# A change to a kernel

A Trainium2 kernel in raw Bass. Each change is traced through the code before it is run; then its result is given, and at the end why.

## The inputs

From the reference program:

~~~python
D_MODEL = 1024
BATCH = 1
SEQ = 1024
DEPTH = 2
N_MIXERS = 2
N_LAYERS_A = (DEPTH + 1) // 2
N_LAYERS_B = DEPTH // 2
CHUNK = 64
EPS = 1e-6
GDN_HEADS = 8
GDN_DK = 128
GDN_DV = 128
GDN_CONV = 4
GDN_QK = GDN_HEADS * GDN_DK
GDN_V = GDN_HEADS * GDN_DV
GDN_QKV = 2 * GDN_QK + GDN_V
GDN_IN = 2 * GDN_QK + 2 * GDN_V + 2 * GDN_HEADS
GLA_HEADS = 4
GLA_DK = D_MODEL // 2 // GLA_HEADS
GLA_DV = D_MODEL // GLA_HEADS
GLA_GATE_RANK = 16
GLA_TAU = 16.0
GLA_K = GLA_HEADS * GLA_DK
GLA_V = GLA_HEADS * GLA_DV
GLA_IN = 2 * GLA_K + 2 * GLA_V + GLA_GATE_RANK
D_FF = 2816
FFN_CONV = 3
kernel_name = "hybrid_gdn_gla_convglu_sandwich"
_drawn_inputs = setup_inputs
def setup_inputs(seed: int = 0) -> dict:
    key = jax.random.key(seed)
    ks = jax.random.split(key, 20)
    f32 = jnp.float32
    nrm = lambda k, shape, scale: jax.random.normal(k, shape, f32) * scale
    gain = lambda k, shape: 1.0 + 0.05 * jax.random.normal(k, shape, f32)
    dt = jnp.exp(jax.random.uniform(ks[4], (N_LAYERS_A, GDN_HEADS), f32,
                                    np.log(1e-3), np.log(1e-1)))
    return {
        "x": jax.random.normal(ks[0], (BATCH, SEQ, D_MODEL), f32),
        "gdn_w_in": nrm(ks[1], (N_LAYERS_A, D_MODEL, GDN_IN), D_MODEL ** -0.5),
        "gdn_conv_w": nrm(ks[2], (N_LAYERS_A, GDN_CONV, GDN_QKV), GDN_CONV ** -0.5),
        "gdn_a_log": jnp.log(jax.random.uniform(ks[3], (N_LAYERS_A, GDN_HEADS), f32, 1.0, 16.0)),
        "gdn_dt_bias": dt + jnp.log(-jnp.expm1(-dt)),
        "gdn_o_norm": gain(ks[5], (N_LAYERS_A, GDN_DV)),
        "gdn_w_out": nrm(ks[6], (N_LAYERS_A, GDN_V, D_MODEL), GDN_V ** -0.5),
        "gla_w_in": nrm(ks[7], (N_LAYERS_B, D_MODEL, GLA_IN), D_MODEL ** -0.5),
        "gla_w_gate_up": nrm(ks[8], (N_LAYERS_B, GLA_GATE_RANK, GLA_K), GLA_GATE_RANK ** -0.5),
        "gla_gate_bias": nrm(ks[9], (N_LAYERS_B, GLA_K), 0.1),
        "gla_o_norm": gain(ks[10], (N_LAYERS_B, GLA_DV)),
        "gla_w_out": nrm(ks[11], (N_LAYERS_B, GLA_V, D_MODEL), GLA_V ** -0.5),
        "mix_pre_norm": gain(ks[12], (DEPTH, D_MODEL)),
        "mix_post_norm": gain(ks[13], (DEPTH, D_MODEL)),
        "ffn_pre_norm": gain(ks[14], (DEPTH, D_MODEL)),
        "ffn_post_norm": gain(ks[15], (DEPTH, D_MODEL)),
        "ffn_w_up": nrm(ks[16], (DEPTH, D_MODEL, 2 * D_FF), D_MODEL ** -0.5),
        "ffn_conv_w": nrm(ks[17], (DEPTH, FFN_CONV, 2 * D_FF), FFN_CONV ** -0.5),
        "ffn_w_down": nrm(ks[18], (DEPTH, D_FF, D_MODEL), D_FF ** -0.5),
    }
def setup_inputs(seed=0):
    import zlib
    import numpy as np
    out = dict(_drawn_inputs(seed))
    spreads = {}
    factors = {}
    for name, (base, spread) in spreads.items():
        noise = np.random.default_rng([zlib.crc32(name.encode()), seed]).standard_normal(out[name].shape)
        drawn = base * np.exp(spread * noise) if base else spread * noise
        out[name] = __import__('jax').numpy.asarray(drawn.astype(out[name].dtype))
    for name, factor in factors.items():
        out[name] = (out[name] * factor).astype(out[name].dtype)
    return out
~~~

## The kernel

This version passes the check below. Parts that the changes do not touch are left out, as marked.

~~~python
import math
from contextlib import ExitStack
import concourse.bass as bass
from concourse import mybir
P = 128
T = 1024
D = 1024
KT = D // P
NT = T // P
HALF = 512
EPS = 1e-6
F32 = mybir.dt.float32
# ... lines 13 to 22 left out
RING = 3
def buffers(nc, ctx, home=None):
    def sb(name, shape, dt=F32):
        made = ctx.enter_context(nc.sbuf_tensor(name, shape, dt))
        if home is not None:
            home[made.name] = nc.sbuf_base - 4 * math.prod(shape[1:])
        return made
# ... lines 30 to 35 stand in the diff
        made.append(ctx.enter_context(nc.semaphore(tag + name)))
        return made[-1]
    def clear():
        engines = (nc.gpsimd, nc.sync, nc.scalar, nc.vector, nc.tensor)
        for n, s in enumerate(made):
            engines[n % len(engines)].sem_clear(s)
        nc.all_engine_barrier()
    ctx.callback(clear)
    return sem
def product3(pe, out, w_hi, w_lo, x_hi, x_lo, first, last):
# ... lines 46 to 58 stand in the diff
    h_lo = [sb(f"{n_}hlo{i}", [P, T], F32R) for i in range(PAIR)]
# ... lines 60 to 68 stand in the diff
    s_silu = sem("gate_activated")
    s_h = sem("hidden_made")
    s_hhi = sem("hidden_high")
    s_hlo = sem("hidden_low")
    s_bank = sem("down_bank_full")
    s_free = sem("down_bank_free")
    def slot(c):
        return c % RING
    def turn(g, c):
        return 2 * g + c // RING
    def first_pair(g):
        return (0, 1) if isinstance(g, int) and g == 0 else (-2, -1)
# ... lines 81 to 85 left out
    def sync(sp):
        def load(g, c, source):
            if not (isinstance(g, int) and 6 * g + c < RING):
                sp.wait_ge(s_lo, 6 * g + c - RING + 1)
            sp.dma_start(raw[slot(c)][:, :], source.rearrange("a p f -> p (a f)")) \
                .then_inc(s_raw[slot(c)], 16)
        def up(g, c, j, value):
            load(g, c, w_up[layer, bass.ds(g * PAIR + j + value * FT, 1), :, :])
        def down(g, c, j):
# ... lines 95 to 101 stand in the diff
                down(g, 1, 1)
            up(g, 2, 1, 0)
            up(g, 3, 1, 1)
        sp.dma_start(taps[:, :, :], conv_w[layer]).then_inc(s_taps, 16)
        groups(sp, body, lambda g: (down(g, -2, 0), down(g, -1, 1)))
    def gpsimd(pool):
        def split(g, c):
            pool.wait_ge(s_hi, 6 * g + c + 1)
            k = slot(c)
# ... lines 111 to 117 stand in the diff
        def high(g, c):
            act.wait_ge(s_raw[slot(c)], 16 * turn(g, c) + 16)
            if isinstance(g, int):
                if c >= RING:
                    act.wait_ge(s_up, c - RING + 1)
            elif c in (3, 4):
                act.wait_ge(s_bank, 2 * NT * g)
            else:
                act.wait_ge(s_up, 4 * g + (0, 1, 2, None, None, 3)[c])
            act.activation(w_hi[slot(c)][:, :], raw[slot(c)][:, :], ACT.Copy).then_inc(s_hi, 1)
        def silu(g, j):
            act.wait_ge(s_conv, 4 * g + 2 * j + 1)
            act.activation(gate[:, :], gate[:, :], ACT.Silu).then_inc(s_silu, 1)
        def hidden_high(g, j):
            act.wait_ge(s_h, 2 * g + j + 1)
# ... lines 133 to 139 stand in the diff
            if not first:
                high(g, 0)
                hidden_high(g - 1, 1)
            high(g, 3 if first else 1)
            silu(g, 0)
            if first:
                high(g, 4)
                hidden_high(g, 0)
            else:
                high(g, 2)
                high(g, 3)
                hidden_high(g, 0)
                high(g, 4)
            high(g, 5)
            silu(g, 1)
        high(0, 2)
        groups(act, body, lambda g: hidden_high(g - 1, 1))
    def add_down(dve, g, start, stop):
        for b in range(start, stop):
            dve.wait_ge(s_bank, 2 * NT * g + b + 1)
            part = acc[:, b // 2, (b % 2) * HALF:(b % 2 + 1) * HALF]
            dve.tensor_tensor(part, down_ps[b % 4][:, :], part, ALU.add).then_inc(s_free, 1)
    def add_tile(dve, c, s):
        for half in range(2):
            dve.wait_ge(s_bank, 2 * NT * (GROUPS - 1) + 2 * c + half + 1)
            part = acc[:, bass.ds(c, 1), half * HALF:(half + 1) * HALF].rearrange("p a d -> p (a d)")
            dve.tensor_tensor(part, down_ps[2 * s + half][:, :], part, ALU.add).then_inc(s_free, 1)
    def vector(dve):
# ... lines 168 to 197 left out
        dve.drain().then_inc(s_free, 4)
# ... lines 199 to 211 left out
    def down_bank(pe, g, c, b):
        pe.wait_ge(s_free, 2 * NT * g + b + 1)
        rows = slice(b // 2 * P, (b // 2 + 1) * P)
        cols = slice((b % 2) * HALF, (b % 2 + 1) * HALF)
        for j in range(PAIR):
            s = slot(c + j)
            last = product3(pe, down_ps[b % 4][:, :], h_hi[j][:, rows], h_lo[j][:, rows],
                            w_hi[s][:, cols], w_lo[s][:, cols], j == 0, j == PAIR - 1)
# ... lines 220 to 222 left out
            down_bank(pe, GROUPS - 1, -2, b)
    def tensor(pe):
        def up(g, c, k):
            pe.wait_ge(s_lo, 6 * g + c + 1)
# ... lines 227 to 233 stand in the diff
                    last = product3(pe, up_ps[k % 2][:, cols], w_hi[s][:, f], w_lo[s][:, f],
                                    x_hi[:, kt, cols], x_lo[:, kt, cols], kt == 0, kt == KT - 1)
            last.then_inc(s_up, 1)
        def down_ready(g, c):
            pe.wait_ge(s_lo, 6 * g + 6 + c + 2)
            pe.wait_ge(s_hlo, 2 * g + 2)
        def body(g):
            c = first_pair(g)
            up(g, c[0], 0)
            up(g, c[1], 1)
            if not isinstance(g, int):
# ... lines 245 to 247 left out
            up(g, 2, 2)
            up(g, 3, 3)
        groups(pe, body, lambda g: down_ready(g - 1, -2))
    return dict(sync=sync, gpsimd=gpsimd, scalar=scalar, vector=vector, tensor=tensor, down_tile=down_tile,
                add_tile=add_tile, added=s_free, added_before=4 + 2 * NT * (GROUPS - 1),
                turned=[p[:, :].rearrange("p (k t) -> p k t", k=KT) for p in up_ps], squares=gate)
def token_pass(nc, tag, consts, x_in, x_out, post_gain, pre_gain, x_hi, x_lo, acc=None, lead=None,
               mixed=None, w_out=None):
    ident, eps = consts["ident"], consts["eps"]
    ctx = ExitStack()
    with ctx:
        sb, ps = buffers(nc, ctx)
        n_ = tag + "_"
        sem = semaphores(nc, ctx, n_)
        def ring(name, shape, dt=F32, n=2):
# ... lines 263 to 267 left out
        turned = lead["turned"] if lead else [ps(f"{n_}turned{i}", [P, KT, P]) for i in range(2)]
# ... lines 269 to 272 left out
        s_post = sem("m_normed")
# ... lines 274 to 278 left out
        s_free = sem("turned_free")
        if w_out is not None:
            w_raw = ring("wraw", [P, D], n=4)
            w_hi = sb(n_ + "whi", [P, KT, D], F32R)
            w_lo = sb(n_ + "wlo", [P, KT, D], F32R)
# ... lines 284 to 287 left out
            s_wraw = [sem(f"w_raw{i}") for i in range(4)]
            s_whi = sem("w_high")
# ... lines 290 to 320 left out
        def ahead(i, s):
            return not isinstance(i, int) or 2 <= 2 * i + s < NT - 1
        @block.sync
        def _(sp):
# ... lines 325 to 339 left out
            if w_out is not None:
                load_mixed(0, 0)
                sp.dma_start(w_raw[0][:, :], w_out[0]).then_inc(s_wraw[0], 16)
                load_mixed(1, 1)
                for kt in range(1, KT):
                    if kt >= 4:
                        sp.wait_ge(s_wlo[kt % 2], kt // 2 - 1)
                    sp.dma_start(w_raw[kt % 4][:, :], w_out[kt]).then_inc(s_wraw[kt % 4], 16)
            load_x(0, 0)
            if post_gain is not None:
                sp.dma_start(post[:, :], post_gain.partition_broadcast(P)).then_inc(s_gain, 16)
            load_x(1, 1)
            if pre_gain is not None:
                sp.dma_start(pre[:, :], pre_gain.partition_broadcast(P)).then_inc(s_gain, 16)
# ... lines 354 to 366 left out
        def _(act):
            def mixed_high(i, s):
# ... lines 369 to 371 left out
                act.activation(o_hi[s][:, :, :], o_raw[s][:, :, :], ACT.Copy).then_inc(s_ohi, 1)
            def m_deviation(i, s):
                if w_out is not None:
                    act.wait_ge(s_m, i * 2 + s + 1)
                if lead:
                    act.wait_ge(lead["added"], lead["added_before"] + 2 * (i * 2 + s + 1))
                if not first(i):
                    act.wait_ge(s_post, i * 2 + s - 1)
# ... lines 380 to 394 left out
            if w_out is not None:
                mixed_high(0, 0)
                for kt in range(KT):
                    act.wait_ge(s_wraw[kt % 4], 16 * (kt // 4 + 1))
                    act.activation(w_hi[:, kt, :], w_raw[kt % 4][:, :], ACT.Copy).then_inc(s_whi, 1)
# ... lines 400 to 417 left out
        def split_weight(engine, kt):
            engine.wait_ge(s_whi, kt + 1)
            engine.tensor_tensor(w_lo[:, kt, :], w_raw[kt % 4][:, :], w_hi[:, kt, :].bitcast(F32),
                                 ALU.subtract).then_inc(s_wlo[kt % 2], 1)
        def mixed_low(engine, i, s):
            engine.wait_ge(s_ohi, i * 2 + s + 1)
            engine.tensor_tensor(o_lo[s][:, :, :], o_raw[s][:, :, :], o_hi[s][:, :, :].bitcast(F32),
                                 ALU.subtract).then_inc(s_olo, 1)
        @block.gpsimd
        def _(pool):
# ... lines 428 to 440 left out
        def _(dve):
            def step(i, s, lags):
                if lead and 0 in lags and not (isinstance(i, int) and 2 * i + s >= NT - 1):
                    lead["add_tile"](dve, i * 2 + s + 1, 1 - s)
                if post_gain is not None and 0 in lags:
# ... lines 446 to 450 left out
                    dve.scalar_tensor_tensor(out=xn[s][:, :], in0=m_of(i * 2 + s, s), scalar=rms[s][:, 0:1],
                                             in1=post[:, :], op0=ALU.mult, op1=ALU.mult).then_inc(s_post, 1)
# ... lines 453 to 464 left out
                if 2 in lags:
                    at = bass.ds((i * 2 + s - 2) * P, P)
                    dve.wait_ge(s_xhi, i * 2 + s - 1)
                    dve.tensor_tensor(x_lo[:, :, at], turned[s][:, :, :], x_hi[:, :, at].bitcast(F32),
                                      ALU.subtract).then_inc(s_free, 1)
# ... lines 470 to 477 left out
            dve.wait_ge(s_gain, 16 * ((post_gain is not None) + (pre_gain is not None)))
            dve.drain().then_inc(s_free, 2)
            steps(dve, step)
        @block.tensor
        def _(pe):
# ... lines 483 to 496 left out
            def step(i, s, lags):
                if w_out is not None and 0 in lags and not first(i):
                    pe.wait_ge(s_olo, i * 2 + s + 1)
                    pe.wait_ge(s_post, i * 2 + s - 1)
# ... lines 501 to 506 left out
                if pre_gain is not None and 2 in lags:
                    pe.wait_ge(s_xs, i * 2 + s - 1)
                    pe.wait_ge(s_free, i * 2 + s - 1)
# ... lines 510 to 519 left out
def constants(nc, ctx):
    sb, _ = buffers(nc, ctx)
# ... lines 522 to 552 left out
def first_pass(nc, consts, x_in, pre_gain, x_hi, x_lo):
    ident, eps = consts["ident"], consts["eps"]
    ctx = ExitStack()
    with ctx:
        sb, ps = buffers(nc, ctx)
        sem = semaphores(nc, ctx, "first_")
        RINGS = 4
# ... lines 560 to 564 left out
        turned = [ps(f"first_turned{i}", [P, KT, P]) for i in range(RINGS)]
# ... lines 566 to 569 left out
        s_turn, s_hi, s_lo = sem("x_turned"), sem("x_high"), sem("x_low")
        block = ctx.enter_context(nc.Block())
        @block.sync
        def _(sp):
            for c in range(NT):
                sp.dma_start(xt[c][:, :], x_in[c]).then_inc(s_x[c], 16)
                if c == 0:
                    sp.dma_start(pre[:, :], pre_gain.partition_broadcast(P)).then_inc(s_gain, 16)
        @block.gpsimd
        def _(pool):
# ... lines 580 to 583 left out
        def _(act):
# ... lines 585 to 592 left out
            def high(c):
                act.wait_ge(s_turn, c + 1)
                act.activation(x_hi[:, :, c * P:(c + 1) * P], turned[c % RINGS][:, :, :], ACT.Copy).then_inc(s_hi, 1)
# ... lines 596 to 602 left out
        def _(dve):
# ... lines 604 to 613 left out
            def low(c):
                at = slice(c * P, (c + 1) * P)
                dve.wait_ge(s_hi, c + 1)
                dve.tensor_tensor(x_lo[:, :, at], turned[c % RINGS][:, :, :], x_hi[:, :, at].bitcast(F32),
                                  ALU.subtract).then_inc(s_lo, 1)
# ... lines 619 to 625 left out
        def _(pe):
            for c in range(NT):
                pe.wait_ge(s_xs, c + 1)
                if c >= RINGS:
                    pe.wait_ge(s_lo, c - RINGS + 1)
# ... lines 631 to 634 left out
GDN_HEADS = 8
# ... lines 636 to 641 left out
SLOTS = 2
def token_logits(pe, out, x_hi, x_lo, w_hi, w_lo):
    for half in range(2):
        t = slice(half * HALF, (half + 1) * HALF)
        for kt in range(KT):
            last = product3(pe, out[:, t], w_hi[:, kt, :], w_lo[:, kt, :], x_hi[:, kt, t], x_lo[:, kt, t],
                            kt == 0, kt == KT - 1)
    return last
def wide(column, n=P):
# ... lines 651 to 662 stand in the diff
    post, pre = rows[6:8]
    s_wraw = [sem(f"out_w_raw{n}") for n in range(KT)]
    s_whi, s_wlo = sem("out_w_high"), sem("out_w_low")
    s_oraw = [sem(f"mixed_arrived{n}") for n in range(NT)]
# ... lines 667 to 672 left out
    s_mstd, s_post, s_xn = sem("m_deviation"), sem("m_normed"), sem("x_updated")
    s_xstd, s_xs, s_turn, s_xhi, s_free = (sem(x) for x in ("x_deviation", "x_normed", "x_turned", "x_high",
                                                            "turned_free"))
    def tokens(t):
        return slice(t * P, (t + 1) * P)
    def halves(half):
        return slice(half * HALF, (half + 1) * HALF)
    def m_ps(t):
        if t < E:
            return (late_ps, *(x.rearrange("p k t -> p (k t)") for x in turned[::-1]))[t % 3]
        return part_ps if (t - E) % 2 == 0 else late_ps
    def m_of(t):
        return acc[t] if t < E else m_ps(t)[:, :]
    class Sync:
        @staticmethod
        def weight(sp, kt):
            sp.dma_start(w_raw[kt][:, :], w_out[kt]).then_inc(s_wraw[kt], 16)
        @staticmethod
        def mixed_tile(sp, t):
            sp.dma_start(x_raw[:, 0:early, tokens(t)],
                         mixed[0:early, :, tokens(t)].rearrange("k p t -> p k t")).then_inc(s_oraw[t], 16)
        @staticmethod
        def load_x(sp, t):
            sp.dma_start(xt[t % 2], x_in[t]).then_inc(s_xin[t % 2], 16)
        @staticmethod
        def passes(sp):
# ... lines 699 to 704 stand in the diff
                    sp.dma_start(x_out[t - 1], xn[(t - 1) % 2]).then_inc(s_xout[(t - 1) % 2], 16)
                if t + 1 < NT:
                    Sync.load_x(sp, t + 1)
            sp.wait_ge(s_xn, NT)
            sp.dma_start(x_out[NT - 1], xn[(NT - 1) % 2]).then_inc(s_xout[(NT - 1) % 2], 16)
            for n in range(2):
                sp.wait_ge(s_xout[n], 16 * (NT // 2))
    class Scalar:
        @staticmethod
        def weight(act, kt):
            act.wait_ge(s_wraw[kt], 16)
            act.activation(w_hi[kt][:, :], w_raw[kt][:, :], ACT.Copy).then_inc(s_whi, 1)
        @staticmethod
        def mixed_tile(act, t):
            act.wait_ge(s_oraw[t], 16)
            act.activation(x_hi[:, 0:early, tokens(t)], x_raw[:, 0:early, tokens(t)], ACT.Copy) \
                .then_inc(s_ohi, 1)
        @staticmethod
        def keep(act, t, half):
            act.wait_ge(s_part, 2 * t + half + 1)
            act.activation(acc[t][:, halves(half)], part_ps[:, halves(half)], ACT.Copy).then_inc(s_kept, 1)
        @staticmethod
        def last_high(act, source, kt, half):
            act.activation(x_hi[:, kt, halves(half)], source[:, halves(half)], ACT.Copy).then_inc(s_lhi, 1)
        @staticmethod
        def passes(act):
# ... lines 731 to 745 left out
            def x_high(t):
                act.wait_ge(s_turn, t + 1)
                act.activation(x_hi[:, :, tokens(t)], turned[t % 2], ACT.Copy).then_inc(s_xhi, 1)
            for t in range(NT + 2):
                if t <= E:
                    m_deviation(t)
                if 0 <= t - 1 < NT:
                    x_deviation(t - 1)
                if t >= 2:
# ... lines 755 to 760 stand in the diff
            pool.wait_ge(s_whi, kt + 1)
            pool.tensor_tensor(w_lo[kt][:, :], w_raw[kt][:, :], w_hi[kt][:, :].bitcast(F32), ALU.subtract) \
                .then_inc(s_wlo, 1)
        @staticmethod
        def mixed_tile(pool, t):
            pool.wait_ge(s_ohi, t + 1)
            lo, raw, hi = (x[:, 0:early, tokens(t)] for x in (x_lo, x_raw, x_hi))
            pool.tensor_tensor(lo, raw, hi.bitcast(F32), ALU.subtract).then_inc(s_olo, 1)
    class Vector:
        @staticmethod
        def last_low(dve, source, kt, half, count):
            dve.wait_ge(s_lhi, count)
            dve.tensor_tensor(x_lo[:, kt, halves(half)], source[:, halves(half)],
                              x_hi[:, kt, halves(half)].bitcast(F32), ALU.subtract).then_inc(s_llo, 1)
        @staticmethod
        def passes(dve):
# ... lines 777 to 781 left out
            def m_normed(t):
# ... lines 783 to 785 left out
                dve.scalar_tensor_tensor(out=xn[t % 2], in0=m_of(t), scalar=rms[:, t:t + 1], in1=post,
                                         op0=ALU.mult, op1=ALU.mult).then_inc(s_post, 1)
# ... lines 788 to 796 left out
            def x_low(t):
                dve.wait_ge(s_xhi, t + 1)
                dve.tensor_tensor(x_lo[:, :, tokens(t)], turned[t % 2], x_hi[:, :, tokens(t)].bitcast(F32),
                                  ALU.subtract).then_inc(s_free, 1)
# ... lines 801 to 814 left out
    class Tensor:
# ... lines 816 to 840 left out
        def passes(pe):
            def turn(t):
                pe.wait_ge(s_xs, t + 1)
                if t >= 2:
                    pe.wait_ge(s_free, t - 1)
# ... lines 846 to 856 left out
            for t in range(E + 1, NT):
# ... lines 858 to 860 left out
                else:
                    pe.wait_ge(s_post, t - 1)
                for half in range(2):
                    for kt in range(early):
                        Tensor.product(pe, m_ps(t), t, half, kt, kt == 0, False)
                        if kt == early // 2 and turned_tiles <= t - 2:
# ... lines 867 to 877 stand in the diff
        home = {}
        sb, ps = buffers(nc, ctx, home)
        sem = semaphores(nc, ctx, "g_")
        H = GDN_HEADS
        raw = [sb(f"g_raw{i}", [P, D]) for i in range(SLOTS)]
        w_hi = [sb(f"g_whi{i}", [P, D], F32R) for i in range(SLOTS)]
        w_lo = [sb(f"g_wlo{i}", [P, D], F32R) for i in range(SLOTS)]
# ... lines 885 to 890 left out
        kt = chunks("kt")
# ... lines 892 to 928 left out
        scratch = [sb(f"g_{x}", [P, 2 * NT]) for x in ("ss", "std", "rms")]
# ... lines 930 to 932 left out
        lane_a = sb("g_lanea", [P, 2 * BLOCK8])
        lane_x = sb("g_lanex", [P, 2 * BLOCK8])
        lane_y = sb("g_laney", [P, B * B // 4])
        back = [sb(f"g_back{i}", [P, 2, NT, 2 * B]) for i in range(2)]
        in_half = sb("g_inhalf", [P, 2])
        in_quarter = sb("g_inquarter", [P, 4])
        pa = ps("g_pa", [P, T])
        pm = ps("g_pm", [P, T])
        pt = ps("g_pt", [P, 2 * T])
        logitsT_ps = pt[0:2 * H, 0:T]
        logits_ps = pt[:, T:T + NT * 2 * H].rearrange("p (c n) -> p c n", c=NT)
        b_logits = logits_ps[:, :, 0:H].rearrange("p c h -> p h c")
        a_logits = logits_ps[:, :, H:2 * H].rearrange("p c h -> p h c")
        cum_ps, total_ps = (pt[:, T + HALF + i * H * NT:T + HALF + (i + 1) * H * NT] for i in range(2))
        cumT_ps = pt[0:H * NT, T + 2 * P:T + 3 * P]
        def by_chunk(x, at=0):
            return x[:, at:at + T].rearrange("p (c t) -> p c t", c=NT)
        s_raw = [sem(f"w_raw{i}") for i in range(SLOTS)]
        s_hi, s_lo = sem("w_high"), sem("w_low")
# ... lines 952 to 968 left out
        s_near, s_back, s_first = sem("near_blocks_copied"), sem("near_inverse_turned"), sem("near_inverse_spread")
# ... lines 970 to 985 left out
        homes = ((raw[0], w_hi[0]), (w_lo[0], columns), (u[1], first), (firstT, from_start), (u[0], raw[1]),
                 (w_hi[1], w_lo[1]), (cT, aT), (kT, qT))
        out_lo = [placed(nc, f"g_outlo{n}", [P, D], F32R, home[lo.name]) for n, (lo, _) in enumerate(homes)]
        out_raw = [placed(nc, f"g_outraw{n}", [P, D], F32, home[lo.name]) for n, (lo, _) in enumerate(homes)]
        out_hi = [placed(nc, f"g_outhi{n}", [P, D], F32R, home[hi.name]) for n, (_, hi) in enumerate(homes)]
        kept = [vT[:, :], flat(kt), flat(decay), flat(kb)]
        rows = [flat(x) for x in (invT, vb, wTn, m1, inv, on, kn, qdT)]
# ... lines 993 to 999 stand in the diff
        def final(h):
            return isinstance(h, int) and h == H - 1
        def slot(k):
# ... lines 1003 to 1007 left out
        block = ctx.enter_context(nc.Block())
# ... lines 1009 to 1015 left out
        def _(sp):
            sp.dma_start(gate_raw[:, :, :], w_gates).then_inc(s_gw, 16)
            def load(h, k):
                s = slot(k)
                sp.dma_start(raw[s][:, :], w_in[bass.ds(4 * h + k + 1, 1), :, :].rearrange("a p f -> p (a f)")) \
                    .then_inc(s_raw[s], 16)
# ... lines 1022 to 1029 left out
            sp.dma_start(taps[:, :, :], conv_w).then_inc(s_taps, 16)
            sp.dma_start(gain[:, :], o_gain).then_inc(s_taps, 16)
            def load_columns(h):
                if not peeled(h):
                    sp.wait_ge(s_dx, 2 * h)
                sp.dma_start(columns[:, :], cum_rows[bass.ds(h, 1), :].partition_broadcast(P)).then_inc(s_col, 16)
            sp.wait_ge(s_cumT, 1)
            sp.dma_start(cum_rows.rearrange("h (c t) -> (h c) t", c=NT), cumT[:, :]).then_inc(s_rows, 16)
            sp.wait_ge(s_rows, 16)
            load_columns(0)
            def body(h):
                for k in (1, 2) if final(h) else (1, 2, 3, 4):
                    sp.wait_ge(s_lo, begun(h, k - SLOTS))
# ... lines 1043 to 1047 left out
            def after(h):
# ... lines 1049 to 1059 left out
                SyncTail.mixed_tile(sp, 1)
                sp.wait_ge(s_g, H)
                SyncTail.weight(sp, 7)
                for t in range(2, NT):
# ... lines 1064 to 1069 stand in the diff
        def _(pool):
            for i in range(2):
                pool.memset(u[i][:, 0:pad], 0.0)
            pool.memset(lane_x[:, :], 0.0)
# ... lines 1074 to 1076 left out
            def split(h, k):
                pool.wait_ge(s_hi, begun(h, k))
                s = slot(k)
                pool.tensor_tensor(w_lo[s][:, :], raw[s][:, :], w_hi[s][:, :].bitcast(F32), ALU.subtract) \
                    .then_inc(s_lo, 1)
# ... lines 1082 to 1096 left out
            def spread(h, i):
                pool.wait_ge(s_back, 2 * h + i + 1)
                pool.tensor_tensor((first, firstT)[i][:, :, :].rearrange("p c (q x) -> p c q x", q=4),
                                   back[i][:, 0, :, :].unsqueeze(2).to_broadcast([P, NT, 4, 2 * B]),
                                   in_quarter[:, :].unsqueeze(1).unsqueeze(3).to_broadcast([P, NT, 4, 2 * B]),
                                   ALU.mult).then_inc(s_first, 1)
# ... lines 1103 to 1125 left out
            def after(h):
                for kt_ in range(1, 5):
                    PoolTail.weight(pool, kt_)
                PoolTail.mixed_tile(pool, 0)
                PoolTail.weight(pool, 5)
                PoolTail.weight(pool, 6)
                PoolTail.mixed_tile(pool, 1)
# ... lines 1133 to 1138 stand in the diff
            def high(h, k):
                s = slot(k)
                act.wait_ge(s_raw[s], 16 * (2 * h + (k + 1) // 2) + 16)
                if not (peeled(h) and k < 1):
                    act.wait_ge(s_a, halves(h, k - SLOTS, 1))
                act.activation(w_hi[s][:, :], raw[s][:, :], ACT.Copy).then_inc(s_hi, 1)
            def evict(h, k, half):
                cols = slice(half * HALF, (half + 1) * HALF)
# ... lines 1147 to 1149 left out
                if k == 3 or (final(h) and k == 2):
                    if half == 0 and not peeled(h):
                        act.wait_ge(s_ost, 16 * h)
                    act.activation(zc[:, cols], pa[:, cols], ACT.Silu).then_inc(s_u, 1)
# ... lines 1154 to 1170 left out
            def key_squares(h):
# ... lines 1172 to 1177 left out
                act.activation(kt[:, :, :], by_chunk(pm), ACT.Copy).then_inc(s_kc, 1)
# ... lines 1179 to 1190 left out
            def scan(h, projects, scans):
# ... lines 1192 to 1198 left out
                for n in range(NT):
                    if scans:
                        act.wait_ge(s_vnp, 8 * (h - 1) + n + 1)
                        act.activation(vn[n % 2][:, :], pt[:, T:T + P], ACT.Copy).then_inc(s_vn, 1)
# ... lines 1203 to 1210 left out
            def output_copy(h):
                act.wait_ge(s_kdp, 8 * h + 8)
                act.activation(on[:, :, :], by_chunk(pt), ACT.Copy).then_inc(s_oc, 1)
# ... lines 1214 to 1225 left out
            def m1_copies(h, n):
                for a in range(2):
# ... lines 1228 to 1233 left out
                    act.activation(out, psum, ACT.Copy).then_inc(s_m1, 1)
# ... lines 1235 to 1239 left out
            def prepare(h):
# ... lines 1241 to 1270 left out
                act.activation(wTn[:, :, :], by_chunk(pm), ACT.Copy, scale=-1.0).then_inc(s_wn, 1)
# ... lines 1272 to 1290 left out
            act.activation(gate_hi[:, :, :], gate_raw[:, :, :], ACT.Copy).then_inc(s_gwhi, 1)
# ... lines 1292 to 1324 left out
        def _(dve):
# ... lines 1326 to 1421 left out
            def near_joined(h, second):
# ... lines 1423 to 1426 left out
                def rows(m):
# ... lines 1428 to 1439 left out
            def near_back(h):
# ... lines 1441 to 1446 left out
                if not peeled(h):
                    dve.wait_ge(s_first, 2 * h)
# ... lines 1449 to 1486 left out
            def join(h, n):
                for a in range(2):
# ... lines 1489 to 1492 left out
                    if n == J - 1:
                        low, high = slice(0, P // 2), slice(P // 2, P)
                        dve.tensor_tensor(invT[low, part, high], invT[low, part, high], x[low, 1, :, high],
                                          ALU.subtract).then_inc(s_t, 1)
# ... lines 1497 to 1499 left out
                    dve.tensor_tensor(invT[:, part, :], wasT[:, part, :], x[:, 1], ALU.subtract).then_inc(s_t, 1)
# ... lines 1501 to 1533 left out
            def make_gates():
                dve.wait_ge(s_gwhi, 1)
                dve.tensor_tensor(gate_lo[:, :, :], gate_raw[:, :, :], gate_hi[:, :, :].bitcast(F32),
                                  ALU.subtract).then_inc(s_gwlo, 1)
# ... lines 1538 to 1562 left out
                dve.tensor_tensor(g_abs[:, :, :], total_ps.rearrange("p (h c) -> p h c", h=H),
                                  gates[:, :, G_CUM, :], ALU.subtract).then_inc(s_gr, 1)
# ... lines 1565 to 1590 left out
        def _(pe):
            def fill(h, *some):
                for n in some:
# ... lines 1594 to 1598 left out
                    if part == 0:
                        pe.wait_ge(s_lo, begun(h, k))
# ... lines 1601 to 1661 left out
            low, high = slice(0, P // 2), slice(P // 2, P)
# ... lines 1663 to 1697 left out
            def prepare(h):
# ... lines 1699 to 1703 left out
                pe.wait_ge(s_first, 2 * h + 2)
# ... lines 1705 to 1735 left out
            def gate_logits():
                pe.wait_ge(s_gwlo, 1)
                token_logits(pe, logitsT_ps, x_hi, x_lo, gate_hi, gate_lo).then_inc(s_lp, 1)
# ... lines 1739 to 1796 left out
GLA_HEADS = 4
GLA_DK = 128
GLA_DV = 256
GLA_RANK = 16
# ... lines 1801 to 1807 stand in the diff
    M = 2 * (N + 1)
    HALVES = 2 * GLA_TILES
    ctx = ExitStack()
    with ctx:
        home = {}
        sb, ps = buffers(nc, ctx, home)
        sem = semaphores(nc, ctx, "l_")
        H = GLA_HEADS
        raw = [sb(f"l_raw{i}", [P, D]) for i in range(SLOTS)]
        w_hi = [sb(f"l_whi{i}", [P, D], F32R) for i in range(SLOTS)]
        w_lo = [sb(f"l_wlo{i}", [P, D], F32R) for i in range(SLOTS)]
# ... lines 1819 to 1822 left out
        up = sb("l_up", [GLA_RANK, GLA_HEADS * P])
# ... lines 1824 to 1829 left out
        kt = sb("l_kt", [P, NT, P])
        v = sb("l_v", [P, NT, GLA_DV])
        on = sb("l_on", [P, NT, GLA_DV])
        state = [sb(f"l_state{i}", [P, GLA_DV]) for i in range(2)]
        cd = sb("l_cd", [P, NT])
        sso, stdo, rso = (sb(f"l_{x}", [P, NT]) for x in ("sso", "stdo", "rso"))
        gain = sb("l_gain", [P, 2])
        pa = ps("l_pa", [P, T])
        pm = ps("l_pm", [P, T])
        pt = ps("l_pt", [P, 2 * T])
        lowT_ps = pm[0:GLA_RANK, :]
        scratch = [sb(f"l_{x}", [P, 2 * NT]) for x in ("ss", "std", "rms")]
        def by_chunk(x):
            return x[:, :].rearrange("p (c t) -> p c t", c=NT)
        s_raw = [sem(f"w_raw{i}") for i in range(SLOTS)]
        s_hi, s_lo = sem("w_high"), sem("w_low")
# ... lines 1846 to 1865 left out
        homes = ((raw[0], w_hi[0]), (w_lo[0], keep), (vT[0], vT[1]), (bh, qT), (kT, ex[0]), (raw[1], w_hi[1]),
                 (w_lo[1], ex[1]), (tmp, kd))
        out_lo = [placed(nc, f"l_outlo{n}", [P, D], F32R, home[lo.name]) for n, (lo, _) in enumerate(homes)]
        out_raw = [placed(nc, f"l_outraw{n}", [P, D], F32, home[lo.name]) for n, (lo, _) in enumerate(homes)]
        out_hi = [placed(nc, f"l_outhi{n}", [P, D], F32R, home[hi.name]) for n, (_, hi) in enumerate(homes)]
        v_rows, on_rows = (x[:, :, :].rearrange("p c d -> p (c d)") for x in (v, on))
        rows = [flat(kt), attn[:, :], v_rows[:, 0:T], v_rows[:, T:2 * T], on_rows[:, 0:T], on_rows[:, T:2 * T],
# ... lines 1873 to 1879 stand in the diff
        def final(h):
            return isinstance(h, int) and h == L
        block = ctx.enter_context(nc.Block())
# ... lines 1883 to 1889 left out
        def _(sp):
            def load(n, k):
                sp.dma_start(raw[k % SLOTS][:, :], w_in[bass.ds(n, 1), :, :].rearrange("a p f -> p (a f)")) \
                    .then_inc(s_raw[k % SLOTS], 16)
# ... lines 1894 to 1901 left out
            sp.dma_start(up[:, :], w_up).then_inc(s_in, 16)
            sp.dma_start(b[:, :], bias).then_inc(s_in, 16)
            sp.dma_start(gain[:, :], o_gain).then_inc(s_in, 16)
            def body(h):
                for k in range(SLOTS, GLA_TILES if final(h) else GLA_TILES + SLOTS):
                    sp.wait_ge(s_lo, GLA_TILES * h + k - SLOTS + 1)
# ... lines 1908 to 1934 left out
        def _(pool):
            def split(h, k):
                pool.wait_ge(s_hi, GLA_TILES * h + k + 1)
                s = k % SLOTS
                pool.tensor_tensor(w_lo[s][:, :], raw[s][:, :], w_hi[s][:, :].bitcast(F32), ALU.subtract) \
                    .then_inc(s_lo, 1)
# ... lines 1941 to 1943 left out
            def after(h):
# ... lines 1945 to 1948 left out
                PoolTail.weight(pool, 5)
                PoolTail.mixed_tile(pool, 1)
                PoolTail.weight(pool, 6)
# ... lines 1952 to 1957 stand in the diff
        @block.scalar
        def _(act):
            def high(h, k):
                act.wait_ge(s_raw[k % SLOTS], 16 * (3 * h + k // 2) + 16)
                if not (peeled(h) and k < SLOTS):
                    act.wait_ge(s_a, HALVES * h + 2 * (k - SLOTS) + 2)
                act.activation(w_hi[k % SLOTS][:, :], raw[k % SLOTS][:, :], ACT.Copy).then_inc(s_hi, 1)
            def evict(h, n):
                act.wait_ge(s_a, HALVES * h + n + 1)
                cols = slice(n % 2 * HALF, (n % 2 + 1) * HALF)
                out = (qT, kT, *vT, *r)[n // 2]
                act.activation(out[:, cols], pa[:, cols], ACT.Copy,
                               scale=float(GLA_DK) ** -0.5 if n < 2 else 1.0).then_inc(s_u, 1)
                if n % 2 and not (final(h) and n // 2 + SLOTS >= GLA_TILES):
                    high(h, n // 2 + SLOTS)
# ... lines 1973 to 2004 left out
            def prepare(h):
# ... lines 2006 to 2022 left out
                act.activation(kt[:, :, :], by_chunk(pm), ACT.Copy).then_inc(s_kt, 1)
# ... lines 2024 to 2028 left out
            act.activation(low_hi[:, :, :], low_raw[:, :, :], ACT.Copy).then_inc(s_lhi, 1)
# ... lines 2030 to 2063 left out
        def _(dve):
# ... lines 2065 to 2074 left out
            def gate_biased(h, half):
# ... lines 2076 to 2078 left out
                dve.tensor_scalar(y[:, cols], pa[:, cols], b[:, bass.ds(h, 1)], None, ALU.add).then_inc(s_y, 1)
# ... lines 2080 to 2093 left out
            def level_exponent(h, n):
# ... lines 2095 to 2099 left out
                dve.tensor_tensor(ex[n % 2][:, :].rearrange("p (b t) -> p b t", t=2 * s), blocks, middle,
                                  ALU.subtract).then_inc(s_sub, 1)
# ... lines 2102 to 2142 left out
            def project(h):
                scans = not peeled(h)
                dve.tensor_copy(up_head[:, :], up[:, bass.ds(h * P, P)]).then_inc(s_up, 1)
# ... lines 2146 to 2214 left out
        def _(pe):
            def project_half(h, n):
# ... lines 2217 to 2219 left out
                pe.wait_ge(s_lo, GLA_TILES * h + k + 1)
# ... lines 2221 to 2229 left out
            def gate_half(h, half):
# ... lines 2231 to 2233 left out
                pe.matmul(pa[:, cols], up_head[:, :], lowT[:, cols], start=True, stop=True).then_inc(s_full, 1)
# ... lines 2235 to 2328 left out
            token_logits(pe, lowT_ps, x_hi, x_lo, low_hi, low_lo).then_inc(s_lowTp, 1)
            heads(pe, body, after)
def build_program(nc, x, gdn_w_in, gdn_w_gates, gdn_conv_w, gdn_a_log, gdn_dt_bias, gdn_o_gain, gdn_w_out,
                  gla_w_in, gla_w_low, gla_w_up, gla_bias, gla_o_gain, gla_w_out, mix_pre, mix_post, ffn_pre,
                  ffn_post, ffn_w_up, ffn_conv_w, ffn_w_down, out):
    x_mid = [nc.dram_tensor(f"x_mid{i}", (NT, P, D), F32, kind="Internal").ap() for i in range(3)]
    mixed = nc.dram_tensor("mixed", (KT, P, T), F32, kind="Internal").ap()
    cum_rows = nc.dram_tensor("cum_rows", (GDN_HEADS, T), F32, kind="Internal").ap()
    with ExitStack() as ctx:
        consts = constants(nc, ctx)
        home = {}
        sb, _ = buffers(nc, ctx, home)
# ... lines 2341 to 2359 stand in the diff
    from concourse.bass_utils import run_bass_kernel_spmd
    a = {name: np.asarray(value) for name, value in inputs.items()}
    def tiles(w):
        return w.reshape(KT, P, -1, P).transpose(2, 1, 0, 3).reshape(-1, P, D)
    def by_partition(v):
        return np.swapaxes(v.reshape(*v.shape[:-1], -1, P), -1, -2)
# ... lines 2366 to 2371 left out
    gdn_tiles = np.stack(order + [q[-1], v[-1], z[-1]])
# ... lines 2373 to 2399 left out
        "ffn_w_up": np.stack([tiles(w) for w in a["ffn_w_up"]]),
# ... lines 2401 to 2411 left out
~~~

## The check

Each version is built for the chip and then run in the instruction-level simulator with its race detector on. The run must end, and the outputs must be finite and agree with the reference within bounds. A version can fail by a data race, a semaphore race, a deadlock, NaN or inf, wrong values, a read of memory that it has not written, or a refusal by the build. The simulator fills memory that was never written with NaN and refuses most reads of bytes that still belong to an earlier tile.

## Change 1, to the kernel above

~~~diff
--- before.py
+++ after.py
@@ -30,6 +30,8 @@
     def ps(name, shape, dt=F32):
         return ctx.enter_context(nc.psum_tensor(name, shape, dt))
     return sb, ps
+def placed(nc, name, shape, dtype, offset):
+    return nc.alloc_sbuf_tensor_at(name, shape, dtype, offset=offset)
 def semaphores(nc, ctx, tag):
     made = []
     def sem(name):
@@ -46,13 +48,37 @@
     pe.matmul(out, w_hi, x_hi, start=first, stop=False)
     pe.matmul(out, w_hi, x_lo, start=False, stop=False)
     return pe.matmul(out, w_lo, x_hi, start=False, stop=last)
-def ffn(nc, ctx, layer, w_up, conv_w, w_down, x_hi, x_lo, acc):
+class FirstWeight:
+    def __init__(self, nc, sem, layer, w_up, x_hi, x_lo, offset):
+        self.source = w_up[layer, 0]
+        self.raw = placed(nc, f"f{layer}_raw0", [P, D], F32, offset)
+        self.w_hi = placed(nc, f"f{layer}_whi0", [P, D], F32R, offset + 4 * D)
+        self.w_lo = placed(nc, f"f{layer}_wlo0", [P, D], F32R, offset + 8 * D)
+        self.x_hi, self.x_lo = x_hi, x_lo
+        self.sem = sem
+        self.s_raw, self.s_hi, self.s_lo = sem("w_raw0"), sem("w_high"), sem("w_low")
+    def load(self, sp):
+        sp.dma_start(self.raw[:, :], self.source).then_inc(self.s_raw, 16)
+    def high(self, act):
+        act.wait_ge(self.s_raw, 16)
+        act.activation(self.w_hi[:, :], self.raw[:, :], ACT.Copy).then_inc(self.s_hi, 1)
+    def low(self, pool):
+        pool.wait_ge(self.s_hi, 1)
+        pool.tensor_tensor(self.w_lo[:, :], self.raw[:, :], self.w_hi[:, :].bitcast(F32), ALU.subtract) \
+            .then_inc(self.s_lo, 1)
+    def half_product(self, pe, out):
+        pe.wait_ge(self.s_lo, 1)
+        for kt in range(KT):
+            f = slice(kt * P, (kt + 1) * P)
+            product3(pe, out, self.w_hi[:, f], self.w_lo[:, f], self.x_hi[:, kt, 0:HALF], self.x_lo[:, kt, 0:HALF],
+                     kt == 0, kt == KT - 1)
+def ffn(nc, ctx, layer, w_up, conv_w, w_down, x_hi, x_lo, acc, ahead):
     sb, ps = buffers(nc, ctx)
     n_ = f"f{layer}_"
-    sem = semaphores(nc, ctx, n_)
-    raw = [sb(f"{n_}raw{i}", [P, D]) for i in range(RING)]
-    w_hi = [sb(f"{n_}whi{i}", [P, D], F32R) for i in range(RING)]
-    w_lo = [sb(f"{n_}wlo{i}", [P, D], F32R) for i in range(RING)]
+    sem = ahead.sem
+    raw = [ahead.raw] + [sb(f"{n_}raw{i}", [P, D]) for i in range(1, RING)]
+    w_hi = [ahead.w_hi] + [sb(f"{n_}whi{i}", [P, D], F32R) for i in range(1, RING)]
+    w_lo = [ahead.w_lo] + [sb(f"{n_}wlo{i}", [P, D], F32R) for i in range(1, RING)]
     gate = sb(f"{n_}gate", [P, T])
     hid = sb(f"{n_}hid", [P, T])
     h_hi = [sb(f"{n_}hhi{i}", [P, T], F32R) for i in range(PAIR)]
@@ -60,9 +86,8 @@
     taps = sb(f"{n_}taps", [P, UP_TILES, FFN_TAPS])
     up_ps = [ps(f"{n_}up{i}", [P, T]) for i in range(2)]
     down_ps = [ps(f"{n_}down{i}", [P, HALF]) for i in range(4)]
-    s_raw = [sem(f"w_raw{i}") for i in range(RING)]
-    s_hi = sem("w_high")
-    s_lo = sem("w_low")
+    s_raw = [ahead.s_raw] + [sem(f"w_raw{i}") for i in range(1, RING)]
+    s_hi, s_lo = ahead.s_hi, ahead.s_lo
     s_up = sem("up_product_done")
     s_taps = sem("taps_loaded")
     s_conv = sem("conv_done")
@@ -95,7 +120,8 @@
             load(g, c, w_down[layer, bass.ds(g * PAIR + j - PAIR, 1), :, :])
         def body(g):
             c = first_pair(g)
-            up(g, c[0], 0, 0)
+            if not isinstance(g, int):
+                up(g, c[0], 0, 0)
             up(g, c[1], 0, 1)
             if not isinstance(g, int):
                 down(g, 0, 0)
@@ -111,7 +137,7 @@
             pool.tensor_tensor(w_lo[k][:, :], raw[k][:, :], w_hi[k][:, :].bitcast(F32), ALU.subtract) \
                 .then_inc(s_lo, 1)
         def body(g):
-            for c in ((0, 1, 2, 3) if isinstance(g, int) else (-2, -1, 0, 1, 2, 3)):
+            for c in ((1, 2, 3) if isinstance(g, int) else (-2, -1, 0, 1, 2, 3)):
                 split(g, c)
         groups(pool, body, lambda g: (split(g, -2), split(g, -1)))
     def scalar(act):
@@ -133,7 +159,6 @@
             if j == 0 and not isinstance(g, int):
                 act.wait_ge(s_bank, 2 * NT * g)
             act.activation(h_hi[j][:, :], hid[:, :], ACT.Copy).then_inc(s_hhi, 1)
-        high(0, 0)
         high(0, 1)
         def body(g):
             first = isinstance(g, int)
@@ -227,7 +252,7 @@
             if not (isinstance(g, int) and 4 * g + k < 2):
                 pe.wait_ge(s_conv, 4 * g + k - 1)
             s = slot(c)
-            for half in range(2):
+            for half in range(1 if isinstance(g, int) and k == 0 else 0, 2):
                 cols = slice(half * HALF, (half + 1) * HALF)
                 for kt in range(KT):
                     f = slice(kt * P, (kt + 1) * P)
@@ -651,12 +676,10 @@
     return column.unsqueeze(2).to_broadcast([P, column.shape[1], n])
 def each(mask, n=NT):
     return mask.unsqueeze(1).to_broadcast([mask.shape[0], n, mask.shape[1]])
-def placed(nc, name, shape, dtype, offset):
-    return nc.alloc_sbuf_tensor_at(name, shape, dtype, offset=offset)
 def flat(x):
     return x[:, :, :].rearrange("p c t -> p (c t)")
 def mixer_tail(nc, sem, eps, ident, w_out, mixed, x_in, x_out, post_gain, pre_gain, x_hi, x_lo, x_raw, early, w_hi, w_lo, w_raw,
-               acc, rows, scratch, part_ps, late_ps, turned):
+               acc, rows, scratch, part_ps, late_ps, turned, follows):
     E = len(acc)
     ss, std, rms = scratch
     xt, xn, xs = (rows[2 * n:2 * n + 2] for n in range(3))
@@ -699,6 +722,7 @@
             sp.dma_start(post, post_gain.partition_broadcast(P)).then_inc(s_gain, 16)
             Sync.load_x(sp, 0)
             sp.dma_start(pre, pre_gain.partition_broadcast(P)).then_inc(s_gain, 16)
+            follows.load(sp)
             for t in range(NT):
                 if t >= 1:
                     sp.wait_ge(s_xn, t)
@@ -755,6 +779,8 @@
                     x_high(t - 2)
                 if E < t < NT:
                     m_deviation(t)
+                if t == NT - 2:
+                    follows.high(act)
     class Pool:
         @staticmethod
         def weight(pool, kt):
@@ -867,11 +893,14 @@
                             turn(turned_tiles)
                             turned_tiles += 1
                     Tensor.late(pe, t, half)
+            pe.wait_ge(s_post, NT - 1)
+            pe.wait_ge(s_free, NT // 2)
+            follows.half_product(pe, part_ps[:, 0:HALF])
             for t in range(turned_tiles, NT):
                 turn(t)
     return Sync, Scalar, Pool, Vector, Tensor
 def gdn(nc, consts, w_in, w_gates, conv_w, a_log, dt_bias, o_gain, x_hi, x_lo, x_raw, mixed, cum_rows, w_out, x_in, x_out,
-        post_gain, pre_gain):
+        post_gain, pre_gain, follows):
     ident, upper, ones, eps = consts["ident"], consts["upper"], consts["ones"], consts["eps"]
     ctx = ExitStack()
     with ctx:
@@ -993,7 +1022,7 @@
         tail = mixer_tail(nc, sem, eps, ident, w_out, mixed, x_in, x_out, post_gain, pre_gain, x_hi, x_lo, x_raw, L,
                           out_hi, out_lo, out_raw, kept, rows, scratch, pa, pt[:, 0:T],
                           [pm[:, :].rearrange("p (k t) -> p k t", k=KT),
-                           pt[:, T:2 * T].rearrange("p (k t) -> p k t", k=KT)])
+                           pt[:, T:2 * T].rearrange("p (k t) -> p k t", k=KT)], follows)
         SyncTail, ScalarTail, PoolTail, VectorTail, TensorTail = tail
         def peeled(h):
             return isinstance(h, int) and h == 0
@@ -1064,6 +1093,7 @@
                     SyncTail.mixed_tile(sp, t)
                 sp.wait_ge(s_kdp, 8 * H)
                 sp.wait_ge(s_oT, H)
+                sp.wait_ge(s_first, 2 * H)
                 SyncTail.passes(sp)
             heads(sp, body, after)
         @block.gpsimd
@@ -1133,6 +1163,7 @@
                 PoolTail.weight(pool, 7)
                 for t in range(2, NT):
                     PoolTail.mixed_tile(pool, t)
+                follows.low(pool)
             heads(pool, body, after)
         @block.scalar
         def _(act):
@@ -1801,7 +1832,7 @@
 GLA_TILES = 6
 GLA_TAU = 16.0
 def gla(nc, consts, w_in, w_small, w_up, bias, o_gain, x_hi, x_lo, x_raw, mixed, w_out, x_in, x_out, post_gain,
-        pre_gain):
+        pre_gain, follows):
     ident, eps, masks = consts["ident"], consts["eps"], consts["masks"]
     sizes = (64, 32, 16, 8, 4, 2, 1)
     N = len(sizes)
@@ -1873,7 +1904,7 @@
                 qd[:, :], rc[0][:, :]]
         tail = mixer_tail(nc, sem, eps, ident, w_out, mixed, x_in, x_out, post_gain, pre_gain, x_hi, x_lo, x_raw, early,
                           out_hi, out_lo, out_raw, [r[0][:, :], r[1][:, :]], rows, scratch, pa, pm,
-                          [pt[:, j * T:(j + 1) * T].rearrange("p (k t) -> p k t", k=KT) for j in range(2)])
+                          [pt[:, j * T:(j + 1) * T].rearrange("p (k t) -> p k t", k=KT) for j in range(2)], follows)
         SyncTail, ScalarTail, PoolTail, VectorTail, TensorTail = tail
         def peeled(h):
             return isinstance(h, int) and h == 0
@@ -1952,6 +1983,7 @@
                 PoolTail.weight(pool, 7)
                 for t in range(2, NT):
                     PoolTail.mixed_tile(pool, t)
+                follows.low(pool)
             split(0, 0)
             split(0, 1)
             heads(pool, body, after)
@@ -2341,19 +2373,26 @@
         x_hi = sb("x_hi", [P, KT, T], F32R)
         x_lo = sb("x_lo", [P, KT, T], F32R)
         x_raw = placed(nc, "x_raw", [P, KT, T], F32, home[x_lo.name])
-        def feed_forward(layer, x_in, x_out, pre_gain):
+        def first_weight(stack, layer):
+            return FirstWeight(nc, semaphores(nc, stack, f"f{layer}_"), layer, ffn_w_up, x_hi, x_lo,
+                               nc.sbuf_usable_end // 32 * 32 - 12 * D)
+        def feed_forward(stack, layer, ahead, x_in, x_out, pre_gain):
             with nc.sbuf_tensor(f"acc{layer}", [P, NT, D], F32) as acc:
-                with ExitStack() as stack:
-                    lead = ffn(nc, stack, layer, ffn_w_up, ffn_conv_w, ffn_w_down, x_hi, x_lo, acc)
+                with stack:
+                    lead = ffn(nc, stack, layer, ffn_w_up, ffn_conv_w, ffn_w_down, x_hi, x_lo, acc, ahead)
                     token_pass(nc, f"after_ffn{layer}", consts, x_in, x_out, ffn_post[layer:layer + 1, :],
                                pre_gain, x_hi, x_lo, acc=acc, lead=lead)
         first_pass(nc, consts, x, mix_pre[0:1, :], x_hi, x_lo)
+        stack = ExitStack()
+        ahead = first_weight(stack, 0)
         gdn(nc, consts, gdn_w_in, gdn_w_gates, gdn_conv_w, gdn_a_log, gdn_dt_bias, gdn_o_gain, x_hi, x_lo, x_raw,
-            mixed, cum_rows, gdn_w_out, x, x_mid[0], mix_post[0:1, :], ffn_pre[0:1, :])
-        feed_forward(0, x_mid[0], x_mid[1], mix_pre[1:2, :])
+            mixed, cum_rows, gdn_w_out, x, x_mid[0], mix_post[0:1, :], ffn_pre[0:1, :], ahead)
+        feed_forward(stack, 0, ahead, x_mid[0], x_mid[1], mix_pre[1:2, :])
+        stack = ExitStack()
+        ahead = first_weight(stack, 1)
         gla(nc, consts, gla_w_in, gla_w_low, gla_w_up, gla_bias, gla_o_gain, x_hi, x_lo, x_raw, mixed, gla_w_out,
-            x_mid[1], x_mid[2], mix_post[1:2, :], ffn_pre[1:2, :])
-        feed_forward(1, x_mid[2], out, None)
+            x_mid[1], x_mid[2], mix_post[1:2, :], ffn_pre[1:2, :], ahead)
+        feed_forward(stack, 1, ahead, x_mid[2], out, None)
 def kernel(**inputs):
     import numpy as np
     import concourse.bacc as bacc
~~~

### Trace

1. The diff in order.
- `placed` moves up unchanged.
- New `FirstWeight`: raw, w_hi and w_lo of slot 0 placed at `offset`, +4096 and +8192 bytes, with `s_raw`, `s_hi`, `s_lo`, and `load`, `high`, `low`, `half_product`.
- `ffn` takes slot 0 and three semaphores from `ahead`. SP drops tile 0, the Pool split becomes (1, 2, 3), `high(0, 0)` goes, and PE's first `up` runs half 1 only.
- `mixer_tail`: `follows.load` after the gain loads, `follows.high` at t == 6, PE waits plus `half_product` into `part_ps[:, 0:HALF]`.
- `gdn`: argument, SP wait `s_first >= 2 * H`, `follows.low` at the end of Pool's `after`. `gla`: argument and `follows.low`.
- `build_program`: the stack and `ahead` are made before each mixer; `feed_forward` closes that stack.

2. Source of tile 0. The removed load used index `g * PAIR + j + value * FT` = 0; `w_up[layer, 0]` is the same [128, 1024] tile. The copy is fp32 to fp32 on SP. `high` is ScalarE SBUF to SBUF, `low` is Pool with SBUF operands only. All are legal places.

3. Semaphore counts across the two blocks. After the mixer: s_raw0 = 16, s_hi = 1, s_lo = 1. In the ffn, does c = 1 still line up? `split(0, 1)` waits s_hi >= 2, and `high(0, 1)` makes it 2. PE `up` for c = 1 waits s_lo >= 2, which is tile 1's split. Load c = 3 waits s_lo >= 1, already met and true, since raw[0] has been split. `high(0, 3)` waits s_raw0 >= 16 * 1 + 16 = 32 and s_up >= 1, so w_hi[0] is free after half 1. `split(0, 3)` waits s_hi >= 4, which follows that same wait. Every later count equals the old one.

4. Lifetime of those semaphores. Could the mixer's exit clear them? `clear` loops over its own `made`; the "g_" and "l_" lists do not hold them. The `f0_` list is made by a separate `semaphores(nc, stack, ...)` call and cleared when `with stack` closes, after `token_pass`. Nesting is last in, first out: f0 names, then g_ names made and released, then the remaining f0 names. The three increments added inside the mixer come from one engine each, in order. The number of semaphores live during gdn grows by three; the full list is left out.

5. Is PSUM carried over at the right address? In gdn, pa, pm and pt take 2 + 2 + 4 = 8 banks, the whole of PSUM, so no other live PSUM tensor precedes pa. In gla the sizes are the same. In the ffn, `up_ps[0]` is the first PSUM tensor, then up 1 (2 banks) and four down banks, again 8. So `part_ps[:, 0:HALF]` and `up_ps[0][:, 0:HALF]` are both bank 0. Half 1 goes to bank 1 with its own start flag at kt = 0; the Trainium skill's PSUM page says such a flag clears bits in the written bank only, not data, so bank 0 keeps its sums. The conv waits for s_up, raised after half 1, on the engine whose matmuls complete in program order.

6. Is bank 0 free when `half_product` starts? `m_ps(t)` is part_ps when (t - E) is even. With E = 4 (gdn): tiles 4 and 6. With E = 2 (gla): 2, 4, 6. Tile 7 uses late_ps in both. `s_post >= 7` means m_normed of tiles 0 to 6 is complete, and m_normed takes its scale from the deviation of the same tile, so ScalarE's read of tile 6 should lie before it (lines 783 to 785 are left out). `keep` concerns tiles below E, earlier. The following `turn` calls write pm and pt in gdn, and pt alone in gla.

7. Are the operands ready? Columns 0:512 are tokens of tiles 0 to 3. `x_low(t)` waits s_xhi >= t + 1 and increments s_free, and `turn` reads that count as tiles; s_free >= 4 covers x_hi and x_lo of tiles 0 to 3. Tiles 4 to 7 lie in disjoint columns. The x_raw alias of x_lo is read by Pool and ScalarE well before the final x is written.

8. Can PE wait for ever? Turns issued inside the loop, gdn: t = 5 gives 0, 1; t = 6 gives 2, 3; t = 7 gives 4, 5. gla: t = 3 gives 0, 1; then 2, 3, 4, 5 for t = 4 to 7. Six turns precede the new waits in each, so x_low(3) needs nothing later from PE. m_normed(6) needs product 6 (done) and `m_deviation(6)`, which stands at the end of ScalarE's iteration 6 behind x_high(4), whose turn(4) is issued. `follows.high` comes after that and waits only for a DMA that SP issues before its t loop. Pool's `low` then waits s_hi >= 1, and PE's s_lo >= 1 follows. While PE is in t = 7, turn(5) needs xs of tile 5, made from `x_deviation(5)` in iteration 6, before `follows.high`. No cycle.

9. Top of SBUF. 12 * 1024 = 12288 bytes hold three 4096-byte rows. In the ffn the stack shrinks by the same 12288 bytes, so the sum changes only by rounding. In gdn the last allocations are lane_a, lane_x, lane_y, back, in_half and in_quarter. `spread` splits 128 as 4 * 2B, giving B = 16: back is 2 * 2 * 8 * 32 * 4 = 4096 bytes, lane_y is 256. The added wait `s_first >= 2 * H` comes from `spread`, the Pool reader of back and in_quarter, two per head, so all 16 are in before `follows.load`. The lanes feed the near inverse that precedes back. Whether the region reaches down to `scratch`, which the tail still uses, depends on sizes in left-out lines.

10. gla adds no such wait. Its printed buffers (64 KiB of x, 24 KiB of slots, 16 KiB for v and on, pairs and single rows) come to around 175 to 185 KiB, below 208 - 12 = 196 KiB; the total cannot be formed exactly, and nothing printed contradicts it.

11. DMA and memory order. In gdn the raw load is issued after SP has waited on s_kdp, s_oT and s_first. `high` waits for the full 16, as the Trainium skill's DMA page asks. w_hi and w_lo of slot 0 are written by ScalarE and Pool strictly after that DMA, so the same waits cover their bytes. ffn `acc` and the rings start from the low end and do not reach slot 0.

12. Weighing. No printed line gives a race, a cycle or a wrong count. The riskiest access is `half_product` into bank 0 while the tail still runs, closed by `pe.wait_ge(s_post, NT - 1)` and `pe.wait_ge(s_free, NT // 2)`. The placement over gdn's last buffers is next, closed by `sp.wait_ge(s_first, 2 * H)` as far as sizes are shown. The version is forecast to pass.

Verdict before the run: it passes the check (chance of passing: 77 in 100).

### Result

The version read memory that it had not written, or went out of bounds.

~~~text
RuntimeError: Attempt to read data for psum tensor f0_up0 (id: 8) accessed memory that's potentially conflicting with
  - g_pa (line 31, 
~~~

## Trying a fix

The message is cut after g_pa's "(line 31,": that number belongs to g_pa and is the `nc.psum_tensor` line in `ps`. The refused read is of `f0_up0`, id 8. `follows.half_product(pe, part_ps[:, 0:HALF])` writes half 0 through `g_pa`, passed by `gdn` as `part_ps`. In `ffn`, `range(1 if isinstance(g, int) and k == 0 else 0, 2)` skips writing that half through `up_ps[0]`, so its reader finds bytes that still belong to `g_pa`. Step 5 matched the banks, but a matching address does not carry ownership. Writer and reader need one allocation, alive from the mixer until the ffn closes. Making it in `first_weight` on the shared stack keeps the early product; `l_pa` and `f1_up0` repeat the slip and take the same cure.

~~~diff
--- before.py
+++ after.py
@@ -85,5 +85,5 @@
     h_lo = [sb(f"{n_}hlo{i}", [P, T], F32R) for i in range(PAIR)]
     taps = sb(f"{n_}taps", [P, UP_TILES, FFN_TAPS])
-    up_ps = [ps(f"{n_}up{i}", [P, T]) for i in range(2)]
+    up_ps = [ahead.bank, ps(f"{n_}up1", [P, T])]
     down_ps = [ps(f"{n_}down{i}", [P, HALF]) for i in range(4)]
     s_raw = [ahead.s_raw] + [sem(f"w_raw{i}") for i in range(1, RING)]
@@ -966,5 +966,5 @@
         in_half = sb("g_inhalf", [P, 2])
         in_quarter = sb("g_inquarter", [P, 4])
-        pa = ps("g_pa", [P, T])
+        pa = follows.bank
         pm = ps("g_pm", [P, T])
         pt = ps("g_pt", [P, 2 * T])
@@ -1866,5 +1866,5 @@
         sso, stdo, rso = (sb(f"l_{x}", [P, NT]) for x in ("sso", "stdo", "rso"))
         gain = sb("l_gain", [P, 2])
-        pa = ps("l_pa", [P, T])
+        pa = follows.bank
         pm = ps("l_pm", [P, T])
         pt = ps("l_pt", [P, 2 * T])
@@ -2375,6 +2375,8 @@
         x_raw = placed(nc, "x_raw", [P, KT, T], F32, home[x_lo.name])
         def first_weight(stack, layer):
-            return FirstWeight(nc, semaphores(nc, stack, f"f{layer}_"), layer, ffn_w_up, x_hi, x_lo,
+            made = FirstWeight(nc, semaphores(nc, stack, f"f{layer}_"), layer, ffn_w_up, x_hi, x_lo,
                                nc.sbuf_usable_end // 32 * 32 - 12 * D)
+            made.bank = stack.enter_context(nc.psum_tensor(f"f{layer}_up0", [P, T], F32))
+            return made
         def feed_forward(stack, layer, ahead, x_in, x_out, pre_gain):
             with nc.sbuf_tensor(f"acc{layer}", [P, NT, D], F32) as acc:
~~~

Both halves of `up_ps[0]` are now written and read through one tensor in each layer. PSUM still totals 8 banks: 2 + 2 + 4 in the mixers and in `ffn`. The shared tensor is made after `first_pass` ends and released with the ffn stack. No count or wait changes. The remaining risk is a fault hidden behind this stop, most likely in `gla`, where the top 12288 bytes of SBUF may meet a buffer whose size is left out. Chance of passing: 80 in 100.

The patched version passed the check.

The pass, which was not a chip run, confirms one handle for both halves and leaves the placement in `gla` unrefused. The patch closes the ownership gap: the bytes stay allocated from mixer to `ffn`. By the printed allocations, the instructions and the PSUM addresses they use stay as they were, so the patch only quiets the check and does not change what a chip would compute. It adds no wait and keeps the early half product, giving up no overlap. The printed code leads to no further place. No run tested the `l_pa` hunk alone, so its need is argued, not proven.

## Why change 1 failed

The check's stated rule decides: most reads of bytes that still belong to an earlier tensor are refused, whatever their values, and this read is one of them. Before the change PE wrote both halves through `up_ps[0]`.

On a chip, the Trainium skill's PSUM page says data persist and `first_mm` clears bits only in the written bank. With both tensors at the start of PSUM the sums would survive, so only the checker objects. The chip was not run.

The trace in hindsight. Step 5 went wrong. It asked whether PSUM is "carried over at the right address" and concluded that "bank 0 keeps its sums". That settles the hardware question but not the stated check. It assumed that an equal address makes the bytes readable under a new name.

The SBUF side was different: `raw`, `w_hi` and `w_lo` of slot 0 keep one handle through `ahead`, while PSUM had none.

Step 12 ranked this access as the riskiest but closed it only by its waits, which order the accesses and do not change who owns the bytes. The trace named no second fault. The SBUF placement and the semaphore scheme of steps 3, 4 and 9 stay in the patched version.

To carry over. When a change computes a result early into memory that a later phase allocates anew, check that the later phase reads it through the same tensor handle. An equal bank or address does not satisfy this simulator.
